# A change to a kernel

A Trainium2 kernel in raw Bass for eight cores. Each change is traced through the code before it is run; then its result is given, and at the end why.

## The inputs

From the reference program:

~~~python
D_MODEL = 1024
BATCH = 16
SEQ = 256
DEPTH = 2
DEC_BATCH = 4
DEC_SEQ = 2048
PAST_LEN = 512
GRID_W = 64
N_HEADS = 8
N_KV_HEADS = 2
HEAD_DIM = 64
GQA_GROUP = N_HEADS // N_KV_HEADS
ATTN_WIDTH = N_HEADS * HEAD_DIM
KV_WIDTH = N_KV_HEADS * HEAD_DIM
WINDOW = 128
BLOCK = 128
ROPE_BASE = 10000.0
CONV_WIDTH = 512
CHUNK = 128
GMLP_WIDTH = 1024
GMLP_GROUPS = 8
GMLP_GROUP_DIM = GMLP_WIDTH // GMLP_GROUPS
D_FF = 2816
EPS = 1e-6
NEG_INF = -1e30
N_EVEN = (DEPTH + 1) // 2
N_ODD = DEPTH // 2
N_ATTN_LAYERS = N_EVEN
EVEN_IN_WIDTH = ATTN_WIDTH + 2 * KV_WIDTH + 3 * CONV_WIDTH
kernel_name = 'hybrid_prefix_diffusion_step'
def setup_inputs(seed: int = 0) -> dict:
    key = jax.random.key(seed)
    ks = jax.random.split(key, 24)
    def nrm(k, shape, scale):
        return jax.random.normal(k, shape, jnp.float32) * scale
    D = D_MODEL
    return {
        'x_prompt': nrm(ks[0], (BATCH, SEQ, D), 1.0),
        'x_sample': nrm(ks[1], (DEC_BATCH, DEC_SEQ, D), 1.0),
        'cache_k': nrm(ks[2], (DEC_BATCH, N_ATTN_LAYERS, PAST_LEN, N_KV_HEADS, HEAD_DIM), 1.0),
        'cache_v': nrm(ks[3], (DEC_BATCH, N_ATTN_LAYERS, PAST_LEN, N_KV_HEADS, HEAD_DIM), 1.0),
        'c': nrm(ks[4], (DEC_BATCH, D), 1.0),
        'c_ctx': nrm(ks[5], (D,), 1.0),
        'ada_w': nrm(ks[6], (DEPTH, D, 6 * D), 0.5 * D ** -0.5),
        'ada_b': nrm(ks[7], (DEPTH, 6 * D), 0.02),
        'norm_mix_g': 1.0 + nrm(ks[8], (DEPTH, D), 0.05),
        'norm_ffn_g': 1.0 + nrm(ks[9], (DEPTH, D), 0.05),
        'w_in_even': nrm(ks[10], (N_EVEN, D, EVEN_IN_WIDTH), D ** -0.5),
        'q_norm_g': 1.0 + nrm(ks[11], (N_EVEN, HEAD_DIM), 0.05),
        'k_norm_g': 1.0 + nrm(ks[12], (N_EVEN, HEAD_DIM), 0.05),
        'sink_logit': nrm(ks[13], (N_EVEN, N_HEADS), 0.5),
        'short_conv_w': nrm(ks[14], (N_EVEN, 3, CONV_WIDTH), 3 ** -0.5),
        'w_out_even': nrm(ks[15], (N_EVEN, ATTN_WIDTH + CONV_WIDTH, D), (ATTN_WIDTH + CONV_WIDTH) ** -0.5),
        'w_in_odd': nrm(ks[16], (N_ODD, D, 2 * GMLP_WIDTH), D ** -0.5),
        'gmlp_norm_g': 1.0 + nrm(ks[17], (N_ODD, GMLP_WIDTH), 0.05),
        'w_spatial': nrm(ks[18], (N_ODD, GMLP_GROUPS, CHUNK, CHUNK), 0.5 * CHUNK ** -0.5),
        'b_spatial': 1.0 + nrm(ks[19], (N_ODD, GMLP_GROUPS, CHUNK), 0.1),
        'w_out_odd': nrm(ks[20], (N_ODD, GMLP_WIDTH, D), GMLP_WIDTH ** -0.5),
        'w_up': nrm(ks[21], (DEPTH, D, 2 * D_FF), D ** -0.5),
        'ffn_conv_w': nrm(ks[22], (DEPTH, 3, 2 * D_FF), 3 ** -0.5),
        'w_down': nrm(ks[23], (DEPTH, D_FF, D), D_FF ** -0.5),
    }
~~~

## The kernel

This version passes the check below. Parts that the changes do not touch are left out, as marked.

~~~python
import math
from collections import deque
from contextlib import ExitStack
import numpy as np
import concourse.bass as bass
import concourse.mybir as mybir
from concourse.bass_utils import run_bass_kernel_spmd
F32 = mybir.dt.float32
BF16 = mybir.dt.bfloat16
U8 = mybir.dt.uint8
AF = mybir.ActivationFunctionType
ALU = mybir.AluOpType
ENGINES = ("pe", "act", "dve", "pool", "sp")
class Acc:
    __slots__ = ("ap", "parts")
    def __init__(self, ap, parts):
        self.ap = ap
        self.parts = parts
    def sub(self, ap):
        return Acc(ap, self.parts)
class T:
    def __init__(self, handle, name, shape, lo=None, hi=None, psum=False):
        self.h = handle
        self.name = name
        self.shape = tuple(shape)
        self.psum = psum
        self.lo = lo
        self.hi = hi
        self.alias = []
        self.ents = []
        self.seen = {}
        self.last = -1
# ... lines 33 to 52 left out
    def whole(self):
        return self[tuple(slice(None) for _ in self.shape)]
def dram(ap):
    return Acc(ap, [])
def _overlap(b1, b2):
    for (l1, h1), (l2, h2) in zip(b1, b2):
        if h1 <= l2 or h2 <= l1:
            return False
    return True
def _covers(b1, b2):
    for (l1, h1), (l2, h2) in zip(b1, b2):
        if l1 > l2 or h1 < h2:
            return False
    return True
class Op:
    __slots__ = ("idx", "eng", "emit", "deps", "is_dma", "sig", "sem", "semval", "waits")
    def __init__(self, idx, eng, emit, is_dma):
        self.idx = idx
        self.eng = eng
        self.emit = emit
        self.deps = set()
        self.is_dma = is_dma
        self.sig = False
        self.sem = None
        self.semval = None
        self.waits = None
class Prog:
    def __init__(self, nc):
        self.nc = nc
        self.ops = []
        self.final_dmas = []
        self.tiles = []
    def place(self, name, shape, dt, base, off, limit):
        size = 4 if dt is F32 else 2
        for s in shape[1:]:
            size *= s
        assert off % 32 == 0 and off + size <= limit, (name, off, size, limit)
        t = T(self.nc.alloc_sbuf_tensor_at(name, list(shape), dt, offset=base + off), name, shape, off, off + size)
        for o in self.tiles:
            if o.lo < t.hi and t.lo < o.hi:
                o.alias.append(t)
                t.alias.append(o)
        self.tiles.append(t)
        return t
    def _inherit(self, t):
        for o in t.alias:
# ... lines 99 to 113 left out
            t.seen[o.name] = o.last
    def add(self, eng, emit, reads=(), writes=(), is_dma=False, after=()):
        op = Op(len(self.ops), eng, emit, is_dma)
        self.ops.append(op)
        for a in after:
            op.deps.add(a.idx)
        rd, wr = [], []
        for a in reads:
            for (t, box) in a.parts:
                (wr if t.psum else rd).append((t, box))
        for a in writes:
            wr.extend(a.parts)
        for (t, _) in rd + wr:
            self._inherit(t)
        for (t, b) in rd:
            for (box, oi, isw) in t.ents:
                if isw and _overlap(box, b):
                    op.deps.add(oi)
            t.ents.append((b, op.idx, False))
        for (t, b) in wr:
            keep = []
            for ent in t.ents:
                box, oi, isw = ent
                if oi == op.idx:
                    keep.append(ent)
                    continue
                if _overlap(box, b):
                    op.deps.add(oi)
                    if _covers(b, box):
                        continue
                keep.append(ent)
            keep.append((b, op.idx, True))
            t.ents = keep
        for (t, _) in rd + wr:
            t.last = op.idx
        op.deps.discard(op.idx)
        return op
    def mm(self, out, lhsT, rhs, start=True, stop=True, **kw):
        return self.add("pe", lambda e: e.matmul(out.ap, lhsT.ap, rhs.ap, start=start, stop=stop, **kw),
                        reads=[lhsT, rhs], writes=[out])
    def transpose(self, out, in_, ident):
        return self.add("pe", lambda e: e.transpose(out.ap, in_.ap, ident.ap),
                        reads=[in_, ident], writes=[out])
    def act(self, out, in_, func, bias=None, scale=None, accum_out=None):
        reads = [in_]
        kw = {}
        if bias is not None:
            if isinstance(bias, Acc):
                reads.append(bias)
                kw["bias"] = bias.ap
            else:
                kw["bias"] = bias
        if scale is not None:
            if isinstance(scale, Acc):
                reads.append(scale)
                kw["scale"] = scale.ap
            else:
                kw["scale"] = scale
        writes = [out]
        if accum_out is not None:
            writes.append(accum_out)
            kw["accum_out"] = accum_out.ap
        return self.add("act", lambda e: e.activation(out.ap, in_.ap, func, **kw), reads=reads, writes=writes)
    def tt(self, eng, out, in0, in1, op):
        return self.add(eng, lambda e: e.tensor_tensor(out.ap, in0.ap, in1.ap, op), reads=[in0, in1], writes=[out])
    def ts(self, eng, out, in0, s1, s2, op0, op1=None):
        reads = [in0]
        a1, a2 = s1, s2
        if isinstance(s1, Acc):
            reads.append(s1)
            a1 = s1.ap
        if isinstance(s2, Acc):
            reads.append(s2)
            a2 = s2.ap
        if op1 is None:
            return self.add(eng, lambda e: e.tensor_scalar(out.ap, in0.ap, a1, a2, op0), reads=reads, writes=[out])
        return self.add(eng, lambda e: e.tensor_scalar(out.ap, in0.ap, a1, a2, op0, op1), reads=reads, writes=[out])
    def stt(self, eng, out, in0, scalar, in1, op0, op1):
        reads = [in0, in1]
        sc = scalar
        if isinstance(scalar, Acc):
            reads.append(scalar)
            sc = scalar.ap
        return self.add(eng, lambda e: e.scalar_tensor_tensor(out.ap, in0.ap, sc, in1.ap, op0, op1),
                        reads=reads, writes=[out])
    def copy(self, eng, out, in_):
        if eng == "act":
            return self.add(eng, lambda e: e.copy(out.ap, in_.ap), reads=[in_], writes=[out])
        return self.add(eng, lambda e: e.tensor_copy(out.ap, in_.ap), reads=[in_], writes=[out])
    def recip(self, out, in_):
        return self.add("dve", lambda e: e.reciprocal(out.ap, in_.ap), reads=[in_], writes=[out])
    def memset(self, eng, out, val):
        return self.add(eng, lambda e: e.memset(out.ap, val), writes=[out])
    def dma(self, q, out, in_, final=False, after=()):
        op = self.add(q, lambda e: e.dma_start(out.ap, in_.ap), reads=[in_], writes=[out], is_dma=True, after=after)
        if final:
            self.final_dmas.append(op)
        return op
# ... lines 212 to 273 left out
    def emit_engine(self, eng_name, e):
        ops = self.ops
        for op in self.per_eng[eng_name]:
            if op.idx in self.pre_wait:
                s, v = self.pre_wait[op.idx]
                e.wait_ge(s, v)
            for d in op.waits:
                p = ops[d]
                e.wait_ge(p.sem, p.semval)
            ins = op.emit(e)
            if op.sig:
                ins.then_inc(op.sem, 16 if op.is_dma else 1)
        if eng_name == "sp":
            for op in self.final_dmas:
                e.wait_ge(op.sem, op.semval)
# ... lines 289 to 291 left out
        def _(e):
            prog.emit_engine("sp", e)
        @block.tensor
        def _(e):
            prog.emit_engine("pe", e)
        @block.scalar
        def _(e):
            prog.emit_engine("act", e)
        @block.vector
        def _(e):
            prog.emit_engine("dve", e)
        @block.gpsimd
        def _(e):
            prog.emit_engine("pool", e)
D = 1024
KC = 8
EPS = 1e-6
DFF = 2816
NFC = 22
NS_IN = 1281
NPR = 256
XW = 1672
C_SA = 1
C_SB = 771
C_P = 1158
PST = 257
USABLE = 212800
class Tok:
    def __init__(self, name, c0, n, cond, pair=False, hc0=None):
        self.name = name
        self.c0 = c0
        self.n = n
        self.cond = cond
        self.pair = pair
        self.hc0 = c0 if hc0 is None else hc0
def cols(t, k, tok, base=None):
    c0 = tok.c0 if base is None else base
    if tok.pair:
        acc = t[:, k, c0:c0 + PST + NPR]
        v = t.h[:, k, c0:c0 + 2 * PST].rearrange("p (a c) -> p a c", a=2)[:, :, 0:NPR]
        return acc.sub(v)
    return t[:, k, c0:c0 + tok.n]
def flat(t, tok):
    acc = t[:, 0:tok.n]
    if tok.pair:
        return acc.sub(t.h[:, 0:2 * NPR].rearrange("p (a c) -> p a c", a=2))
    return acc
def slab_cols(s):
    j0 = 4 * s
    j1 = min(j0 + 4, NFC)
    return j0, j1
def build():
    nc = bass.Bass("TRN2", target_bir_lowering=False)
    def din(name, shape):
        return nc.dram_tensor(name, list(shape), F32, kind="ExternalInput")
    def dout(name, shape):
        return nc.dram_tensor(name, list(shape), F32, kind="ExternalOutput")
# ... lines 349 to 375 left out
    P = Prog(nc)
    es = ExitStack()
    with es:
        arena = es.enter_context(nc.sbuf_tensor("arena", [128, USABLE], U8))
        base = 16512
        sems = {}
        for e in ("pe", "act", "dve", "pool"):
            sems[e] = es.enter_context(nc.semaphore("s_" + e))
        for e, n in (("sp", 16), ("pool", 12)):
            sems["dma_" + e] = [es.enter_context(nc.semaphore(f"d_{e}{i}")) for i in range(n)]
        ps_all = es.enter_context(nc.psum_tensor("ps_b", [128, 8, 512], F32))
# ... lines 387 to 389 left out
        held = set()
        def bank(hold=False):
            ids = pool_banks[0]
            while True:
                i = ids[bank_rr[0] % len(ids)]
                bank_rr[0] += 1
                if i not in held:
                    break
            if hold:
                held.add(i)
            return banks[i]
        def release(b):
            held.discard(banks.index(b))
        def use_banks(ids):
            pool_banks[0] = list(ids)
        cur = [0]
        def al(name, shape, dt=F32):
            size = 4 if dt is F32 else 2
            for s_ in shape[1:]:
                size *= s_
            t = P.place(name, shape, dt, base, cur[0], USABLE)
            cur[0] += -(-size // 32) * 32
            return t
        xT = al("xT", [128, KC, XW])
        hT = al("hT", [128, KC, XW], BF16)
# ... lines 415 to 426 left out
        SL = cur[0]
        PB = SL + 49152
# ... lines 429 to 443 left out
            def __getitem__(self, idx):
                return self.t[:, self.off:self.off + self.n].sub(self.ap[idx])
        sv = {}
        o_ = 0
        for nm, shp in (("cond", [KC, 2]), ("adab", [2, 48]), ("gmix", [2, KC]), ("gffn", [2, KC]), ("qkg", [4]),
                        ("scw", [4, 3]), ("fcw", [2, 2 * NFC, 3]), ("sink", [2, 4]), ("_pad", [16])):
            sv[nm] = View(small, o_, shp)
            o_ += sv[nm].n
        SMALL_N = o_
        def sl(name, shape, off, dt=BF16):
            return P.place(name, shape, dt, base, SL + off, PB)
        def pb(name, shape, off, dt=F32):
            return P.place(name, shape, dt, base, PB + off, USABLE)
        w_qkv = sl("w_qkv", [128, KC, 768], 0)
        w_cj = [sl(f"w_cj{i}", [128, KC, 384], 12288 + 6144 * i) for i in range(3)]
        cosT = sl("cosT", [128, NS_IN], 30720)
        sinT = sl("sinT", [128, NS_IN], 33312)
        h_sx = sl("h_sx", [128, KC, 129], 35904)
        x_sx = sl("x_sx", [128, KC, 129], 40960, F32)
        ada_b = sl("ada_b", [128, KC, 512], 40960)
        ada_a = sl("ada_a", [128, KC, 512], 32768)
        S = [sl("S0", [128, KC, 1024], 0), sl("S1", [128, KC, 1024], 16384), sl("S2", [128, KC, 1024], 32768)]
        ada_f = [pb(f"ada_f{i}", [128, 2, KC, 512], 16384 * i, BF16) for i in range(2)]
        mixT = pb("mixT", [128, KC, XW], 0, BF16)
        KT = pb("KT", [128, 1804], 26752, BF16)
        V1 = pb("V1", [128, 15, 2, 65], 30368, BF16)
        KcT = pb("KcT", [128, 512], 34272, BF16)
        Vc = pb("Vc", [128, 4, 2, 65], 35296, BF16)
        masks = pb("masks", [128, 2, 512], 36352, BF16)
        den = [pb(f"den{i}", [128, 2, 4], 38400 + 32 * i) for i in range(2)]
        sq0 = pb("sq0", [128, KC, 385], 38528, BF16)
        rs0 = [pb(f"rs0_{i}", [128, 385], 44704 + 1568 * i) for i in range(2)]
        tm0 = [pb("tm0_0", [128, 385], 48800), pb("tm0_1", [128, 385], 50848),
               pb("tm0_2", [128, 385], 74208), pb("tm0_3", [128, 385], 75776)]
        knf = pb("knf", [128, 512], 48800)
# ... lines 479 to 484 left out
        PT = [pb(f"PT{i}", [128, 2, 512], 52896 + 2048 * i, BF16) for i in range(4)]
        ON = [pb(f"ON{i}", [128, 4, 2, 64], 61088 + 1024 * i, BF16) for i in range(2)]
# ... lines 487 to 490 left out
        tf0 = [pb(f"tf0_{i}", [128, 456], 62240 + 1824 * i) for i in range(6)]
        n1_sq = sl("n1_sq", [128, KC, 384], 32768)
        n1_rs = [sl(f"n1_rs{i}", [128, 384], 38912 + 1536 * i, F32) for i in range(3)]
        n1_tm = [sl(f"n1_tm{i}", [128, 384], 43520 + 1536 * i, F32) for i in range(3)]
# ... lines 495 to 502 left out
        sqg = pb("sqg", [128, KC, 385], 59520, BF16)
        rsg = [pb(f"rsg{i}", [128, 385], 65696 + 1568 * i) for i in range(3)]
        tmg = [pb(f"tmg{i}", [128, 385], 70400 + 1568 * i) for i in range(4)]
# ... lines 506 to 508 left out
        SA0 = Tok("sa0", C_SA, 384, 0)
        SA1 = Tok("sa1", C_SA + 384, 384, 0)
        SB = Tok("sb", C_SB, 385, 0)
        PP = Tok("p", C_P, 512, 1, pair=True)
        P0 = Tok("p0", C_P, NPR, 1)
        P1 = Tok("p1", C_P + PST, NPR, 1)
        SX = Tok("sx", 0, 129, 0)
        def mod_ap(l, m, k, j):
            return modv[:, l, m * KC + k:m * KC + k + 1, j]
        def ada_half(l, m, hf, wt, b):
            for fc in range(4):
                for k in range(KC):
                    P.mm(b[:, 2 * fc:2 * fc + 2], wt(k, fc), scb[:, k, :], start=(k == 0), stop=(k == KC - 1))
            c0 = m * KC + 4 * hf
            for j in range(2):
                src = b[:, 0:8].sub(b.h[:, 0:8].rearrange("p (c j) -> p c j", j=2)[:, :, j])
                P.tt("dve", modv[:, l, c0:c0 + 4, j], src, sv["adab"][:, l, c0:c0 + 4], ALU.add)
        def ada_gmod(l, which):
            gt = sv["gmix"] if which == 0 else sv["gffn"]
            for j in range(2):
                sc = modv[:, l, (1 + 3 * which) * KC:(2 + 3 * which) * KC, j]
                P.stt("dve", gmod[:, l, which, :, j], sc, 1.0, gt[:, l, :], ALU.add, ALU.mult)
        def nrm_sq(src, tok, sq):
            n = tok.n
            P.act(sq[:, :, 0:n], src[:, :, tok.c0:tok.c0 + n], AF.Square)
        def nrm_mm(tok, sq, b):
            n = tok.n
            for k in range(KC):
                P.mm(b[:, 0:n], ones_bf[:, :], sq[:, k, 0:n], start=(k == 0), stop=(k == KC - 1))
        def nrm_rs(tok, b, rs):
            n = tok.n
            P.act(rs[:, 0:n], b[:, 0:n], AF.Ln, bias=epst[:, 0:1], scale=1.0 / D)
            P.act(rs[:, 0:n], rs[:, 0:n], AF.Exp, scale=-0.5)
        def nrm_ab(l, which, tok, src, dst, rs, tms, hbase=None, light=False):
            n = tok.n
            j = tok.cond
            h0 = tok.c0 if hbase is None else hbase
            def a(k):
                eng = "pool" if light or k % 2 == 1 else "dve"
                P.tt(eng, tms[k % len(tms)][:, 0:n], src[:, k, tok.c0:tok.c0 + n], rs[:, 0:n], ALU.mult)
            def b(k):
                tm = tms[k % len(tms)]
                h_ = dst[:, k, h0:h0 + n]
                g_ = gmod[:, l, which, k:k + 1, j]
                s_ = mod_ap(l, 3 * which, k, j)
                if light or k % 2 == 0:
                    P.act(h_, tm[:, 0:n], AF.Identity, bias=s_, scale=g_)
                else:
                    P.ts("dve", h_, tm[:, 0:n], g_, s_, ALU.mult, ALU.add)
            out = [lambda: a(0), lambda: a(1)]
            for k in range(2, KC):
                out.append(lambda k=k: (a(k), b(k - 2)))
            return out + [lambda: b(KC - 2), lambda: b(KC - 1)]
        def nop():
            return None
        def norm_list(l, which, toks, src, dst, sq, rss, tms, hbases=None, light=False, lag=2, joint=False):
            items = []
            bs = {}
            def mm_(i):
                bs[i] = bank(hold=True)
                nrm_mm(toks[i], sq, bs[i])
            def rs_(i):
                nrm_rs(toks[i], bs[i], rss[i])
                release(bs[i])
            for i, tok in enumerate(toks):
                items.append(lambda i=i: nrm_sq(src, toks[i], sq))
                items += [nop] * (lag - 1)
                items.append(lambda i=i: (mm_(i), rs_(i) if joint else None))
            if not joint:
                items.append(lambda: [rs_(i) for i in range(len(toks))])
            for i, tok in enumerate(toks):
                items += nrm_ab(l, which, tok, src, dst, rss[i], tms, None if hbases is None else hbases[i], light)
            return items
        def dup(dst, src):
            P.copy("pool", hT[:, :, dst:dst + 1], hT[:, :, src:src + 1])
        def oproj(slab, srcT, tok, o, l, gate_m, b, kn=KC):
            n = tok.n
            for k in range(KC):
                P.mm(flat(b, tok), slab[:, k, o * 128:(o + 1) * 128], cols(srcT, k, tok), start=(k == 0), stop=(k == KC - 1))
            P.stt("dve", cols(xT, o, tok), flat(b, tok), mod_ap(l, gate_m, o, tok.cond), cols(xT, o, tok), ALU.mult, ALU.add)
        P.memset("dve", epst.whole(), EPS)
        P.memset("dve", nhalf.whole(), -0.5)
# ... lines 591 to 600 left out
        def ada_first(m, hf, after=()):
            return P.dma("pool", ada_f[1 - m][:, hf], dram(ada_src[:, 0, m, hf]), after=after)
# ... lines 603 to 611 left out
        cnv_src = d_cnv.ap().rearrange("p j (k c) -> p j k c", k=KC)
# ... lines 613 to 618 left out
        side = deque()
        def run_side(n):
            for _ in range(n):
                if side:
                    side.popleft()()
        tms8 = tm0 + qk_t2 + qk_t3
        def pre(tok, rs):
            nrm_sq(xT, tok, sq0)
            b_ = bank(hold=True)
            nrm_mm(tok, sq0, b_)
            nrm_rs(tok, b_, rs)
            release(b_)
        def pre_a(tok, rs):
            for k in range(KC):
                P.tt("pool" if k % 3 == 2 else "dve", tms8[k][:, 0:384], xT[:, k, tok.c0:tok.c0 + 384], rs[:, 0:384], ALU.mult)
        def pre_b(tok, hf):
            for k in range(4 * hf, 4 * hf + 4):
                h_ = hT[:, k, tok.c0:tok.c0 + 384]
                if k % 2 == 0:
                    P.act(h_, tms8[k][:, 0:384], AF.Identity, bias=mod_ap(0, 0, k, 0), scale=gmod[:, 0, 0, k:k + 1, 0])
                else:
                    P.ts("dve", h_, tms8[k][:, 0:384], gmod[:, 0, 0, k:k + 1, 0], mod_ap(0, 0, k, 0), ALU.mult, ALU.add)
        def first_half(m, hf):
            wt = ada_f[1 - m]
            ada_half(0, m, hf, lambda k, fc: wt[:, hf, k, fc * 128:(fc + 1) * 128], bank())
        pre(SA0, rs0[0])
        pre_a(SA0, rs0[0])
        first_half(1, 0)
        pre(SA1, rs0[1])
        first_half(1, 1)
        ada_gmod(0, 0)
        for hf in range(2):
            first_half(0, hf)
            pre_b(SA0, hf)
        pre_a(SA1, rs0[1])
        for hf in range(2):
            pre_b(SA1, hf)
        dup(770, 768)
        P.memset("dve", mixT[:, :, 1156:1158], 0.0)
        P.memset("pool", V1.whole(), 1.0)
        P.memset("pool", Vc.whole(), 1.0)
        qk_pending = deque()
        qk_it = [0]
        def qk_main(src, tok, c, t0):
            it = qk_it[0] % 2
            qk_it[0] += 1
            n = tok.n
            bz = bank(hold=t0 is None)
            for k in range(KC):
                P.mm(flat(bz, tok), w_qkv[:, k, c * 128:(c + 1) * 128], cols(src, k, tok), start=(k == 0), stop=(k == KC - 1))
            P.act(qk_sq[it][:, 0:n], bz[:, 0:n], AF.Square)
            gc = 0 if c < 4 else 1
            if t0 is not None:
                P.copy("act", qk_zb[it][:, 0:n], bz[:, 0:n])
                P.stt("dve", qk_t2[it][:, 0:n], bz[:, 0:n], qkg[:, gc:gc + 1], cosT[:, t0:t0 + n], ALU.mult, ALU.mult)
            qk_pending.append((it, tok, c, t0, bz))
        def qk_rest():
            if not qk_pending:
                return
            it, tok, c, t0, bz = qk_pending.popleft()
            n = tok.n
            gc = 0 if c < 4 else 1
            b2 = bank()
            P.mm(b2[:, 0:n], bones_bf[:, :], qk_sq[it][:, 0:n])
            rs = qk_rs[it]
            P.act(rs[:, 0:n], b2[:, 0:n], AF.Ln, bias=epst[:, 0:1], scale=1.0 / 64)
            P.act(rs[:, 0:n], rs[:, 0:n], AF.Exp, scale=-0.5)
            if t0 is not None:
                b3 = bank()
                P.mm(b3[:, 0:n], rmat_bf[:, :], qk_zb[it][:, 0:n])
                P.stt("dve", qk_t3[it][:, 0:n], b3[:, 0:n], qkg[:, 2 + gc:3 + gc], sinT[:, t0:t0 + n], ALU.mult, ALU.mult)
                P.tt("dve", qk_t2[it][:, 0:n], qk_t2[it][:, 0:n], qk_t3[it][:, 0:n], ALU.add)
                if c < 4:
                    dst = cols(mixT, c, tok)
                elif tok is SX:
                    dst = KT[:, XW:XW + n]
                else:
                    dst = KT[:, tok.c0:tok.c0 + n]
                P.tt("pool", dst, qk_t2[it][:, 0:n], rs[:, 0:n], ALU.mult)
            else:
                release(bz)
                if c < 4:
                    P.stt("dve", cols(mixT, c, tok), flat(bz, tok), qkg[:, gc:gc + 1], flat(rs, tok), ALU.mult, ALU.mult)
                else:
                    P.stt("dve", knf[:, 0:n], bz[:, 0:n], qkg[:, gc:gc + 1], rs[:, 0:n], ALU.mult, ALU.mult)
                    kv = KT[:, C_P:C_P + PST + NPR].sub(
                        KT.h[:, C_P:C_P + 2 * PST].rearrange("p (a c) -> p a c", a=2)[:, :, 0:NPR])
                    P.copy("pool", kv, flat(knf, tok))
                    P.dma("sp", dram(d_nk.ap()), knf.whole(), final=True)
        def v_unit(src, c0, nt, vb, pblk=None):
            bz = bank()
            for k in range(KC):
                P.mm(bz[0:nt, 0:128], src[:, k, c0:c0 + nt], w_qkv[:, k, 640:768], start=(k == 0), stop=(k == KC - 1))
            bv = bz[0:nt, 0:128].sub(bz.h[0:nt, 0:128].rearrange("p (h d) -> p h d", h=2))
            P.copy("act", V1[0:nt, vb, :, 0:64], bv)
            if pblk is not None:
                P.copy("dve", vst[0:nt, pblk, :], bz[0:nt, 0:128])
        cv_it = [0]
        WIN = [(1, 383), (384, 385), (771, 450), (1221, 450)]
        def conv_parts(j, wi):
            c0, n = WIN[wi]
            wt = w_cj[j if j < 3 else 1]
            it = cv_it[0] % 2
            cv_it[0] += 1
            m_, a_ = cv_m[it], cv_a[it]
            def mm3(bi):
                b = bank()
                for k in range(KC):
                    P.mm(b[:, 0:n + 2], wt[:, k, bi * 128:(bi + 1) * 128], hT[:, k, c0 - 1:c0 + n + 1],
                         start=(k == 0), stop=(k == KC - 1))
                return b
            scw = sv["scw"]
            def p0():
                b = mm3(2)
                P.copy("act", m_[:, 0:n + 2], b[:, 0:n + 2])
            def p1():
                b = mm3(1)
                P.tt("dve", m_[:, 0:n + 2], b[:, 0:n + 2], m_[:, 0:n + 2], ALU.mult)
            def p2():
                b = mm3(0)
                P.act(a_[:, 0:n], m_[:, 1:n + 1], AF.Identity, scale=scw[:, j, 1:2])
                P.stt("dve", a_[:, 0:n], m_[:, 0:n], scw[:, j, 0:1], a_[:, 0:n], ALU.mult, ALU.add)
                P.stt("dve", a_[:, 0:n], m_[:, 2:n + 2], scw[:, j, 2:3], a_[:, 0:n], ALU.mult, ALU.add)
                P.tt("dve", mixT[:, 4 + j, c0:c0 + n], b[:, 1:n + 1], a_[:, 0:n], ALU.mult)
            return [p0, p1, p2]
        def step(q, cv=None, ns=1):
            parts = deque(conv_parts(*cv)) if cv is not None else deque()
            if parts:
                parts.popleft()()
                run_side(ns)
            if q is not None:
                qk_main(*q)
                run_side(ns)
            if parts:
                parts.popleft()()
                run_side(ns)
            if len(qk_pending) > 1 or (q is None and qk_pending):
                qk_rest()
            if parts:
                parts.popleft()()
        def v_units(src, c0, vb, n, ns):
            for b_ in range(n):
                v_unit(src, c0 + 128 * b_, 128, vb + b_)
                run_side(ns)
        ada_ld = deque([(0, m, hf) for m in (2, 3, 4, 5) for hf in range(2)] + [(1, m, hf) for m in range(6) for hf in range(2)])
        ada_in = {}
        def ada_issue(buf):
            if ada_ld and buf.name not in ada_in:
                l, m, hf = ada_ld.popleft()
                P.dma("pool", buf.whole(), dram(ada_src[:, l, m, hf]))
                ada_in[buf.name] = (l, m, hf, buf)
        def ada_use(buf, b):
            if buf.name in ada_in:
                l, m, hf, bf = ada_in.pop(buf.name)
                ada_half(l, m, hf, lambda k, fc: bf[:, k, fc * 128:(fc + 1) * 128], b)
                if hf == 1 and m in (1, 4):
                    ada_gmod(l, 0 if m == 1 else 1)
        P.dma("sp", x_sx.whole(), dram(d_x4.ap()), after=[lx2])
        P.dma("sp", xT[:, :, 1158:1671], dram(d_x3.ap()))
        step((hT, SA0, 4, 0))
        step((hT, SA0, 0, 0))
        for j in range(1, 3):
            P.dma("pool", w_cj[j].whole(), dram(cnv_src[:, j]))
        P.dma("pool", ident_bf.whole(), dram(d_cst.ap()[:, 1, :]))
        for c in (1, 2, 3):
            step((hT, SA0, c, 0))
        v_units(hT, 1, 0, 3, 1)
        step((hT, SA1, 4, 384))
        side.extend(norm_list(0, 0, [SB], xT, hT, sq0, [rs0[0]], tm0))
        side.append(lambda: dup(769, 771))
        step((hT, SA1, 0, 384), (0, 0))
        step((hT, SA1, 1, 384))
        step((hT, SA1, 2, 384), (1, 0))
        side.extend(norm_list(0, 0, [SX], x_sx, h_sx, sq0, [rs0[1]], tm0))
        side.append(lambda: P.copy("pool", hT[:, :, 1156:1157], h_sx[:, :, 1:2]))
        step((hT, SA1, 3, 384))
        v_units(hT, 385, 3, 3, 1)
        step(None, (2, 0), 2)
        run_side(99)
        def ada_stage1():
            ada_use(ada_b, bank())
            ada_issue(ada_b)
        ada_issue(ada_b)
        side.extend(norm_list(0, 0, [P0, P1], xT, hT, sq0, rs0, tm0))
        step((hT, SB, 4, 768))
        step((hT, SB, 0, 768))
        step((hT, SB, 1, 768), (0, 1))
        step((hT, SB, 2, 768))
        ada_stage1()
        step((hT, SB, 3, 768), (1, 1))
        step((h_sx, SX, 4, 1152))
        v_units(hT, 771, 6, 3, 1)
        v_unit(h_sx, 0, 128, 9)
        run_side(1)
        v_unit(h_sx, 128, 1, 10)
        ada_stage1()
        step(None, (2, 1), 3)
        run_side(99)
        step((hT, PP, 4, None), (1, 2))
        step((hT, PP, 0, None), (1, 3))
        P.dma("pool", w_cj[1].whole(), dram(cnv_src[:, 3]))
        ada_stage1()
        step((hT, PP, 1, None), (0, 2))
        step((hT, PP, 2, None), (0, 3))
        ada_stage1()
        step((hT, PP, 3, None))
        for pb_ in range(4):
            v_unit(hT, (C_P if pb_ < 2 else C_P + PST) + 128 * (pb_ % 2), 128, 11 + pb_, pb_)
        qk_rest()
        P.dma("sp", dram(d_nv.ap()), vst.whole(), final=True)
        P.dma("pool", KcT.whole(), dram(d_ck.ap()))
        for h in range(2):
            P.dma("pool", Vc[:, :, h, 0:64], dram(d_cv.ap()[:, :, h, :]))
        P.dma("pool", masks.whole(), dram(d_msk.ap()))
        S_woe = S[0]
        P.dma("pool", S_woe.whole(), dram(d_woe.ap().rearrange("p (k c) -> p k c", k=KC)))
        P.act(srow[0:1, :, :, 64], sv["sink"][0:1, :, :], AF.Exp)
        step(None, (2, 2))
        ada_stage1()
        step(None, (2, 3))
        use_banks([7])
        def kcol(kb):
            return 1 + 128 * kb if kb < 6 else (771 + 128 * (kb - 6) if kb < 9 else XW + 128 * (kb - 9))
        units = []
        it = 0
        for ps_ in range(2):
# ... lines 845 to 862 left out
        def at_S(i):
            it_, q0, qn, qw, ki, nk, kt, kc0, vt, vb, kn, mk = units[i]
            sp_ = 2 * (i % 2)
            for h in range(2):
                hs = slice(h * 64, (h + 1) * 64)
                Sb = banks[sp_ + h]
                so = Sb[0:kn, 0:4 * qn].sub(Sb.h[0:kn, 0:4 * qn].rearrange("p (a c) -> p a c", a=4))
                P.mm(so, kt[hs, kc0:kc0 + kn], mixT[hs, 0:4, q0:q0 + qn])
        def at_E(i):
            it_, q0, qn, qw, ki, nk, kt, kc0, vt, vb, kn, mk = units[i]
            sp_ = 2 * (i % 2)
            pt = PT[i % 4]
            src = Acc(ps_all[0:kn, sp_:sp_ + 2, 0:4 * qn], banks[sp_][:, :].parts + banks[sp_ + 1][:, :].parts)
            P.act(pt[0:kn, :, 0:4 * qn], src, AF.Exp)
            if mk is not None:
                for h in range(2):
                    P.tt("dve", pt[0:kn, h, :], pt[0:kn, h, :], masks[0:kn, mk, :], ALU.mult)
        def at_PV(i):
            it_, q0, qn, qw, ki, nk, kt, kc0, vt, vb, kn, mk = units[i]
            pt = PT[i % 4]
            for h in range(2):
                O = banks[4 + (2 * it_ + h) % 3]
# ... lines 885 to 891 left out
            if ki == nk - 1:
                dn, on = den[it_ % 2], ON[it_ % 2]
                for h in range(2):
                    O = banks[4 + (2 * it_ + h) % 3]
# ... lines 896 to 900 left out
        def at_T(i):
# ... lines 902 to 907 left out
            for c in range(4):
                P.transpose(tb[:, :].sub(tv[:, c * 128:c * 128 + qn]),
                            on[0:qn, c, :, :].sub(on.h[0:qn, c, :, :].rearrange("p h d -> p (h d)")),
                            ident_bf[0:qn, 0:qn])
            P.copy("dve", mixT[:, 0:4, q0:q0 + qw],
                   tb[:, :].sub(tv[:, 0:512].rearrange("p (a c) -> p a c", a=4)[:, :, 0:qw]))
        fill = deque()
        for wi in (3, 2, 1, 0):
            fill.extend(conv_parts(3, wi))
        def op_items(slab, srcT, tok, l):
            return [lambda o=o: oproj(slab, srcT, tok, o, l, 2, bank()) for o in range(KC)]
        last_of = {}
        for i, u in enumerate(units):
            last_of[u[0]] = i
        def ready_p():
            fill.extend(op_items(S_woe, mixT, PP, 0))
            fill.append(lambda: side.extend(norm_list(0, 1, [P0, P1], xT, hT, sq0, rs0, tm0, joint=True)))
        def ready_sb():
            fill.extend(op_items(S_woe, mixT, SB, 0))
            fill.append(lambda: side.extend(norm_list(0, 1, [SB], xT, hT, sq0, [rs0[0]], tm0, joint=True) + [lambda: dup(769, 771)]))
        def ready_sa1():
            fill.extend(op_items(S_woe, mixT, SA1, 0))
            fill.append(lambda: side.extend(norm_list(0, 1, [SA1], xT, hT, sq0, [rs0[1]], tm0, joint=True) + [lambda: dup(770, 768)]))
        add_after = {last_of[3]: ready_p, last_of[it_of[6]]: ready_sb, last_of[it_of[3]]: ready_sa1}
        wup_src = d_wup.ap()
        def wup_issue(l, s, slot):
            j0, j1 = slab_cols(s)
            w = 256 * (j1 - j0)
            P.dma("pool", slot[:, :, 0:w], dram(wup_src[:, l, 8192 * s:8192 * s + 8 * w].rearrange("p (k c) -> p k c", k=KC)))
        NU = len(units)
        ada_n = [0]
        def ada_turn():
            abuf = (ada_b, ada_a)[ada_n[0] % 2]
            ada_n[0] += 1
            ada_use(abuf, bank())
            ada_issue(abuf)
        def ada_ok(i):
            return True
        def do_fill():
            if fill:
                fill.popleft()()
        for i in range(NU + 3):
            if i < NU:
# ... lines 951 to 999 left out
        def ffn_rest(pend):
            if pend:
                tg_, tv_, n, act, j, off = pend.pop()
                P.act(tg_[:, 0:n], tg_[:, 0:n], AF.Silu)
                P.tt("pool", act[:, j, off:off + n], tg_[:, 0:n], tv_[:, 0:n], ALU.mult)
# ... lines 1005 to 1048 left out
        WA = [(1, 384, 0), (385, 384, 384)]
# ... lines 1050 to 1052 left out
        def hook00(s, ui):
            if fq and not (s == 0 and ui < 1):
                fq.popleft()()
            if ui == 2 and (ada_in or ada_ld):
                ada_turn()
        def nxt00(s):
            if s == 1:
                wup_issue(0, 1, S[0])
# ... lines 1061 to 1066 left out
        fq.extend(norm_list(1, 0, [SB3, P0, P1], xT, hT, n1_sq, n1_rs, n1_tm, light=True))
        wio_src = d_wio.ap().rearrange("p u (k c) -> p u k c", k=KC)
        def hook01(s, ui):
            for _ in range(1 + ui % 2):
                if s >= 1 and fq:
                    fq.popleft()()
        def nxt01(s):
            if s == 1:
                P.dma("pool", S[0].whole(), dram(wio_src[:, 1]))
            elif s == 2:
                assert not fq
                P.dma("pool", S[2].whole(), dram(d_woo.ap().rearrange("p (k c) -> p k c", k=KC)))
        ffn_pass(0, WA, act0, tf0, wdn0, [(SA0, 0, False), (SA1, 384, False)], False, nxt01, hook01, nohook,
                 lambda: P.dma("pool", S[1].whole(), dram(wio_src[:, 0])))
        while fq:
# ... lines 1082 to 1086 left out
        SBU = Tok("sbu", C_SB, 258, 0)
        SBN = Tok("sbn", C_SB, 257, 0)
        def u_group(o, tok):
            b = bank()
            for k in range(KC):
                P.mm(flat(b, tok), slabU[:, k, o * 128:(o + 1) * 128], cols(hT, k, tok), start=(k == 0), stop=(k == KC - 1))
            P.act(cols(uT, o, tok), flat(b, tok), AF.Gelu_apprx_tanh)
        nq = deque(norm_list(1, 0, [SA1, SA0], xT, hT, sqg, rsg[0:2], tmg, lag=3))
        for o in range(KC):
            for tok in (PP, SBU):
                u_group(o, tok)
                for _ in range(2):
                    if nq:
                        nq.popleft()()
        while nq:
            nq.popleft()()
        def g_a(c0, cp):
            gv_, ssq_, vn_ = gv[cp % 2], ssq[cp % 4], vn[cp % 2]
# ... lines 1105 to 1110 left out
            P.memset("pool", ssq_[:, 0:1], 0.0)
            P.act(junk[:, :], gv_[:, :], AF.Square, accum_out=ssq_[:, 0:1])
            P.ts("pool", ssq_[:, 0:1], ssq_[:, 0:1], 1.0 / D, EPS, ALU.mult, ALU.add)
            P.tt("pool", ssq_[:, 1:2], ssq_[:, 0:1], nhalf[:, 0:1], ALU.pow)
            P.stt("dve", vn_[:, :], gv_[:, :], ssq_[:, 1:2], gvn[:, :], ALU.mult, ALU.mult)
        def g_b(c0, m, cp):
            vn_ = vn[cp % 2]
            for gh in range(2):
# ... lines 1119 to 1126 left out
                uv = uT[:, gh * 4:gh * 4 + 4, c0:c0 + m]
                P.tt("pool", uv, uv, tview, ALU.mult)
        chunks = [(C_P, 128), (C_P + 128, 128), (C_P + PST, 128), (C_P + PST + 128, 128)]
        chunks += [(kcol(cb), 2 if cb == 8 else 128) for cb in (8, 7, 6, 5, 4, 3, 2, 1, 0)]
        ng = deque()
        def n2_list(toks, rss, hbases, light=False):
            return norm_list(1, 1, toks, xT, hT, sqg, rss, tmg, hbases, light, lag=3)
        zeros = [lambda cz=cz: P.memset("pool", hT[:, :, cz:cz + 1], 0.0) for cz in (1028, 1285, 1542)]
        ngp = lambda: ng.extend(zeros + n2_list([P0, P1], rsg[0:2], [1029, 1286]))
        ngb = lambda: ng.extend(n2_list([SBN], [rsg[2]], [C_SB]) + [lambda: dup(769, 771)])
        nga = lambda: ng.extend(n2_list([SA1], [rsg[0]], [385]) + [lambda: dup(770, 768)])
        fill.extend([lambda o=o: u_group(o, SA1) for o in range(KC)])
        fill.extend([lambda o=o: u_group(o, SA0) for o in range(KC)])
        fill.append(lambda: wup_issue(1, 0, S[1]))
        gready = {4: lambda: fill.extend(op_items(slabO, uT, PP, 1) + [ngp]),
                  7: lambda: fill.extend(op_items(slabO, uT, SBU, 1) + [ngb]),
                  10: lambda: fill.extend(op_items(slabO, uT, SA1, 1) + [nga])}
        per = [2, 2, 2, 2, 2, 2, 2, 2, 2, 3, 3, 3, 4, 4]
        NC_ = len(chunks)
        for i in range(NC_ + 1):
            def slot(n):
                for _ in range(n):
                    if fill:
                        fill.popleft()()
                    if ng:
                        ng.popleft()()
# ... lines 1153 to 1173 left out
        fq.extend(n2_list([SA0], [rsg[1]], [C_SA], light=True))
        def hook10(s, ui):
            for _ in range(1 + ui % 2):
                if fq and not (s == 0 and ui < 1):
                    fq.popleft()()
        def nxt10(s):
            if s == 1:
                wup_issue(1, 1, S[0])
        def store(o, tok):
            if tok is PP:
                P.dma("sp", dram(d_yp.ap()[:, o, :].rearrange("p (a c) -> p a c", a=2)), cols(xT, o, tok), final=True)
            else:
                t0 = {"sa0": 0, "sa1": 384, "sbo": 768}[tok.name]
                P.dma("sp", dram(d_ys.ap()[:, o, t0:t0 + tok.n]), cols(xT, o, tok), final=True)
        SBO = Tok("sbo", C_SB, 256, 0)
# ... lines 1189 to 1196 left out
_CACHE = {}
def _consts():
# ... lines 1199 to 1211 left out
    masks = np.stack([np.tile(m_prev, (1, 4)), np.tile(m_next, (1, 4))], axis=1)
# ... lines 1213 to 1226 left out
def _fm(x):
    n = x.shape[0]
    return np.ascontiguousarray(x.T.reshape(KC, 128, n).transpose(1, 0, 2))
def _slab(w, kc):
    return np.ascontiguousarray(w.reshape(kc, 128, w.shape[1]).transpose(1, 0, 2))
def kernel(x_prompt, x_sample, cache_k, cache_v, c, c_ctx, ada_w, ada_b, norm_mix_g, norm_ffn_g,
# ... lines 1233 to 1236 left out
    c, c_ctx, ada_w, ada_b = f(c), f(c_ctx), f(ada_w), f(ada_b)
# ... lines 1238 to 1241 left out
    def fm(v, nchunk):
        return np.ascontiguousarray(f(v).reshape(nchunk, 128).T)
# ... lines 1244 to 1265 left out
    def swap(g):
        return g.reshape(2, 2, 16)[:, ::-1].reshape(64)
    qg, kg = f(q_norm_g)[0], f(k_norm_g)[0]
    qkg = np.stack([np.tile(v, 2) for v in (qg, kg, swap(qg), swap(kg))], axis=1)
# ... lines 1270 to 1279 left out
    def variant(mirror):
        tap = [2, 1, 0] if mirror else [0, 1, 2]
        scw = scw_n[tap].reshape(3, 4, 128).transpose(2, 1, 0)
        fcw = fcw_n[:, tap].reshape(2, 3, 44, 128).transpose(3, 0, 2, 1)
        w = wsp[:, ::-1, ::-1] if mirror else wsp
        w_sT = np.ascontiguousarray(w.transpose(2, 0, 1))
        b = bspn[:, ::-1] if mirror else bspn
        bsp = np.ascontiguousarray(np.broadcast_to(b[None], (128, 8, 128)))
        return scw, fcw, {"w_sT": w_sT, "bsp": bsp}
# ... lines 1289 to 1301 left out
        scw, fcw, vm = var[1 if mirror else 0]
# ... lines 1303 to 1326 left out
        sl = slice(None, None, -1) if core % 2 == 1 else slice(None)
# ... lines 1328 to 1337 left out
~~~

## The check

Each version is built for the chip and then run in the instruction-level simulator with its race detector on. The run must end, and the outputs must be finite and agree with the reference within bounds. A version can fail by a data race, a semaphore race, a deadlock, NaN or inf, wrong values, a read of memory that it has not written, or a refusal by the build. The simulator fills memory that was never written with NaN and refuses most reads of bytes that still belong to an earlier tile.

## Change 1, to the kernel above

~~~diff
--- before.py
+++ after.py
@@ -459,7 +459,6 @@
         cosT = sl("cosT", [128, NS_IN], 30720)
         sinT = sl("sinT", [128, NS_IN], 33312)
         h_sx = sl("h_sx", [128, KC, 129], 35904)
-        x_sx = sl("x_sx", [128, KC, 129], 40960, F32)
         ada_b = sl("ada_b", [128, KC, 512], 40960)
         ada_a = sl("ada_a", [128, KC, 512], 32768)
         S = [sl("S0", [128, KC, 1024], 0), sl("S1", [128, KC, 1024], 16384), sl("S2", [128, KC, 1024], 32768)]
@@ -469,6 +468,7 @@
         V1 = pb("V1", [128, 15, 2, 65], 30368, BF16)
         KcT = pb("KcT", [128, 512], 34272, BF16)
         Vc = pb("Vc", [128, 4, 2, 65], 35296, BF16)
+        x_sx = pb("x_sx", [128, KC, 129], 34272)
         masks = pb("masks", [128, 2, 512], 36352, BF16)
         den = [pb(f"den{i}", [128, 2, 4], 38400 + 32 * i) for i in range(2)]
         sq0 = pb("sq0", [128, KC, 385], 38528, BF16)
@@ -528,9 +528,9 @@
             for j in range(2):
                 sc = modv[:, l, (1 + 3 * which) * KC:(2 + 3 * which) * KC, j]
                 P.stt("dve", gmod[:, l, which, :, j], sc, 1.0, gt[:, l, :], ALU.add, ALU.mult)
-        def nrm_sq(src, tok, sq):
+        def nrm_sq(src, tok, sq, k0=0, k1=KC):
             n = tok.n
-            P.act(sq[:, :, 0:n], src[:, :, tok.c0:tok.c0 + n], AF.Square)
+            P.act(sq[:, k0:k1, 0:n], src[:, k0:k1, tok.c0:tok.c0 + n], AF.Square)
         def nrm_mm(tok, sq, b):
             n = tok.n
             for k in range(KC):
@@ -561,7 +561,7 @@
             return out + [lambda: b(KC - 2), lambda: b(KC - 1)]
         def nop():
             return None
-        def norm_list(l, which, toks, src, dst, sq, rss, tms, hbases=None, light=False, lag=2, joint=False):
+        def norm_list(l, which, toks, src, dst, sq, rss, tms, hbases=None, light=False, lag=2, joint=False, sqn=2):
             items = []
             bs = {}
             def mm_(i):
@@ -571,7 +571,9 @@
                 nrm_rs(toks[i], bs[i], rss[i])
                 release(bs[i])
             for i, tok in enumerate(toks):
-                items.append(lambda i=i: nrm_sq(src, toks[i], sq))
+                w_ = KC // sqn
+                for p_ in range(sqn):
+                    items.append(lambda i=i, p_=p_: nrm_sq(src, toks[i], sq, w_ * p_, w_ * (p_ + 1)))
                 items += [nop] * (lag - 1)
                 items.append(lambda i=i: (mm_(i), rs_(i) if joint else None))
             if not joint:
@@ -734,11 +736,11 @@
             def p1():
                 b = mm3(1)
                 P.tt("dve", m_[:, 0:n + 2], b[:, 0:n + 2], m_[:, 0:n + 2], ALU.mult)
+                P.ts("pool", a_[:, 0:n], m_[:, 1:n + 1], scw[:, j, 1:2], None, ALU.mult)
+                P.stt("pool", a_[:, 0:n], m_[:, 0:n], scw[:, j, 0:1], a_[:, 0:n], ALU.mult, ALU.add)
+                P.stt("pool", a_[:, 0:n], m_[:, 2:n + 2], scw[:, j, 2:3], a_[:, 0:n], ALU.mult, ALU.add)
             def p2():
                 b = mm3(0)
-                P.act(a_[:, 0:n], m_[:, 1:n + 1], AF.Identity, scale=scw[:, j, 1:2])
-                P.stt("dve", a_[:, 0:n], m_[:, 0:n], scw[:, j, 0:1], a_[:, 0:n], ALU.mult, ALU.add)
-                P.stt("dve", a_[:, 0:n], m_[:, 2:n + 2], scw[:, j, 2:3], a_[:, 0:n], ALU.mult, ALU.add)
                 P.tt("dve", mixT[:, 4 + j, c0:c0 + n], b[:, 1:n + 1], a_[:, 0:n], ALU.mult)
             return [p0, p1, p2]
         def step(q, cv=None, ns=1):
@@ -779,6 +781,7 @@
         step((hT, SA0, 0, 0))
         for j in range(1, 3):
             P.dma("pool", w_cj[j].whole(), dram(cnv_src[:, j]))
+        ada_issue(ada_b)
         P.dma("pool", ident_bf.whole(), dram(d_cst.ap()[:, 1, :]))
         for c in (1, 2, 3):
             step((hT, SA0, c, 0))
@@ -789,8 +792,6 @@
         step((hT, SA1, 0, 384), (0, 0))
         step((hT, SA1, 1, 384))
         step((hT, SA1, 2, 384), (1, 0))
-        side.extend(norm_list(0, 0, [SX], x_sx, h_sx, sq0, [rs0[1]], tm0))
-        side.append(lambda: P.copy("pool", hT[:, :, 1156:1157], h_sx[:, :, 1:2]))
         step((hT, SA1, 3, 384))
         v_units(hT, 385, 3, 3, 1)
         step(None, (2, 0), 2)
@@ -798,30 +799,31 @@
         def ada_stage1():
             ada_use(ada_b, bank())
             ada_issue(ada_b)
-        ada_issue(ada_b)
         side.extend(norm_list(0, 0, [P0, P1], xT, hT, sq0, rs0, tm0))
         step((hT, SB, 4, 768))
         step((hT, SB, 0, 768))
         step((hT, SB, 1, 768), (0, 1))
+        ada_stage1()
         step((hT, SB, 2, 768))
+        step((hT, SB, 3, 768), (1, 1), 2)
+        v_units(hT, 771, 6, 3, 2)
         ada_stage1()
-        step((hT, SB, 3, 768), (1, 1))
+        step(None, (2, 1), 2)
+        run_side(99)
+        side.extend(norm_list(0, 0, [SX], x_sx, h_sx, sq0, [rs0[1]], tm0))
+        side.append(lambda: P.copy("pool", hT[:, :, 1156:1157], h_sx[:, :, 1:2]))
+        step((hT, PP, 4, None), (1, 3), 2)
+        step((hT, PP, 0, None), (0, 3), 2)
+        step((hT, PP, 1, None), (2, 3), 2)
+        run_side(99)
+        ada_stage1()
+        step((hT, PP, 2, None), (1, 2))
+        P.dma("pool", w_cj[1].whole(), dram(cnv_src[:, 3]))
+        step((hT, PP, 3, None), (0, 2))
         step((h_sx, SX, 4, 1152))
-        v_units(hT, 771, 6, 3, 1)
+        ada_stage1()
         v_unit(h_sx, 0, 128, 9)
-        run_side(1)
         v_unit(h_sx, 128, 1, 10)
-        ada_stage1()
-        step(None, (2, 1), 3)
-        run_side(99)
-        step((hT, PP, 4, None), (1, 2))
-        step((hT, PP, 0, None), (1, 3))
-        P.dma("pool", w_cj[1].whole(), dram(cnv_src[:, 3]))
-        ada_stage1()
-        step((hT, PP, 1, None), (0, 2))
-        step((hT, PP, 2, None), (0, 3))
-        ada_stage1()
-        step((hT, PP, 3, None))
         for pb_ in range(4):
             v_unit(hT, (C_P if pb_ < 2 else C_P + PST) + 128 * (pb_ % 2), 128, 11 + pb_, pb_)
         qk_rest()
@@ -835,7 +837,6 @@
         P.act(srow[0:1, :, :, 64], sv["sink"][0:1, :, :], AF.Exp)
         step(None, (2, 2))
         ada_stage1()
-        step(None, (2, 3))
         use_banks([7])
         def kcol(kb):
             return 1 + 128 * kb if kb < 6 else (771 + 128 * (kb - 6) if kb < 9 else XW + 128 * (kb - 9))
@@ -921,13 +922,13 @@
             last_of[u[0]] = i
         def ready_p():
             fill.extend(op_items(S_woe, mixT, PP, 0))
-            fill.append(lambda: side.extend(norm_list(0, 1, [P0, P1], xT, hT, sq0, rs0, tm0, joint=True)))
+            fill.append(lambda: side.extend(norm_list(0, 1, [P0, P1], xT, hT, sq0, rs0, tm0, joint=True, sqn=4)))
         def ready_sb():
             fill.extend(op_items(S_woe, mixT, SB, 0))
-            fill.append(lambda: side.extend(norm_list(0, 1, [SB], xT, hT, sq0, [rs0[0]], tm0, joint=True) + [lambda: dup(769, 771)]))
+            fill.append(lambda: side.extend(norm_list(0, 1, [SB], xT, hT, sq0, [rs0[0]], tm0, joint=True, sqn=4) + [lambda: dup(769, 771)]))
         def ready_sa1():
             fill.extend(op_items(S_woe, mixT, SA1, 0))
-            fill.append(lambda: side.extend(norm_list(0, 1, [SA1], xT, hT, sq0, [rs0[1]], tm0, joint=True) + [lambda: dup(770, 768)]))
+            fill.append(lambda: side.extend(norm_list(0, 1, [SA1], xT, hT, sq0, [rs0[1]], tm0, light=True) + [lambda: dup(770, 768)]))
         add_after = {last_of[3]: ready_p, last_of[it_of[6]]: ready_sb, last_of[it_of[3]]: ready_sa1}
         wup_src = d_wup.ap()
         def wup_issue(l, s, slot):
@@ -1091,7 +1092,7 @@
             for k in range(KC):
                 P.mm(flat(b, tok), slabU[:, k, o * 128:(o + 1) * 128], cols(hT, k, tok), start=(k == 0), stop=(k == KC - 1))
             P.act(cols(uT, o, tok), flat(b, tok), AF.Gelu_apprx_tanh)
-        nq = deque(norm_list(1, 0, [SA1, SA0], xT, hT, sqg, rsg[0:2], tmg, lag=3))
+        nq = deque(norm_list(1, 0, [SA1, SA0], xT, hT, sqg, rsg[0:2], tmg, lag=5))
         for o in range(KC):
             for tok in (PP, SBU):
                 u_group(o, tok)
@@ -1130,7 +1131,7 @@
         chunks += [(kcol(cb), 2 if cb == 8 else 128) for cb in (8, 7, 6, 5, 4, 3, 2, 1, 0)]
         ng = deque()
         def n2_list(toks, rss, hbases, light=False):
-            return norm_list(1, 1, toks, xT, hT, sqg, rss, tmg, hbases, light, lag=3)
+            return norm_list(1, 1, toks, xT, hT, sqg, rss, tmg, hbases, light, lag=5)
         zeros = [lambda cz=cz: P.memset("pool", hT[:, :, cz:cz + 1], 0.0) for cz in (1028, 1285, 1542)]
         ngp = lambda: ng.extend(zeros + n2_list([P0, P1], rsg[0:2], [1029, 1286]))
         ngb = lambda: ng.extend(n2_list([SBN], [rsg[2]], [C_SB]) + [lambda: dup(769, 771)])
~~~

### Trace

1. The hunks, in order.
 - `x_sx` moves from the slab region (SL+40960) to `pb("x_sx", [128, KC, 129], 34272)`, F32 by default.
 - `nrm_sq` gets a k range, and `norm_list` gets `sqn=2`, which cuts the square into pieces on ACT.
 - `conv_parts`: three tap operations move from ACT/DVE in `p2` to Pool at the end of `p1`, on `a_` and `m_`.
 - `ada_issue(ada_b)` moves forward, ahead of the `ident_bf` load.
 - The SX norm, the SX steps, the PP steps and the conv windows are reordered, and `step(None, (2, 3))` is removed.
 - `sqn=4` is set on two lists, and `ready_sa1` changes from `joint=True` to `light=True`.
 - `lag=3` becomes `lag=5` in two places.

2. Bytes of the new `x_sx`. 8*129*4 = 4128, so it covers PB+34272 to PB+38400. `V1` ends at 30368 + 15*2*65*2 = 34268, below it. `den0` starts at 38400, above it. Inside it lie `KcT` 34272..35296, `Vc` 35296..36336 (4*2*65*2 = 1040) and `masks` 36352..38400. `place` asserts 32-byte alignment (34272 = 32*1071) and the limit, both of which hold. It also registers the aliases, and the builder accepts the placement.

3. Who writes the aliased tiles, and when? `KcT` and `masks` are each loaded by `.whole()` DMAs after the PP steps, after the last `x_sx` read. `Vc` differs. Its full write is `P.memset("pool", Vc.whole(), 1.0)`, placed beside the `V1` memset and before the steps. Later only `P.dma("pool", Vc[:, :, h, 0:64], ...)` writes it. Column 64 keeps whatever lay there before.

4. Does `x_sx` land between those two writes? `P.dma("sp", x_sx.whole(), dram(d_x4.ap()), after=[lx2])` is added after the memset and before `step((hT, SA0, 4, 0))`. It writes all 4128 bytes per partition, column 64 of `Vc` included. In the old layout `x_sx` lay at SL+40960, below PB, so the ones survived. No printed line writes column 64 again. The body of `_inherit` is partly left out; if it orders aliases as its use in `add` suggests, the DMA follows the memset and the ones are lost on every schedule.

5. Is column 64 used? `srow[0:1, :, :, 64]` receives exp(sink), and `V1` is set to 1.0 before its 64 data columns are copied, so index 64 carries the softmax denominator. The body of `at_PV` is left out; `den` and the 65-wide tiles agree with that use. The cache blocks therefore add sums of P times stray x bytes.

6. What values are these? Element e of `Vc` starts 1024+2e bytes into `x_sx`. For r = 2*kb + h, column 64 is e = 65r + 64: r=0 gives 64, r=1 gives 129, r=2 gives 194, r=7 gives 519. For h=0, e is even, so the bf16 is the low half of an fp32 word. For h=1 it is the high half, an ordinary x value of either sign. A low half is mantissa noise: its bf16 exponent field is all ones about once in 256. With 4 blocks and 128 partitions there are 512 such values per core, so about two NaN or inf per core, and about sixteen over eight cores. Others reach 1e30 and beyond. A NaN in one row spoils the denominator sum of that cache block for every query of the kv head. The body of `kernel` that fills `d_x4` is partly left out; it is taken here to hold rows of x.

7. Conv taps on Pool. Does anything read PSUM? `m_`, `a_` and `scw` are on-chip tiles and the matmul output `b` is not an operand, so the Trainium skill's ban on GpSimd touching PSUM is kept. The in-place `a_` chain has equal boxes on the same partitions, so each Q7 core reads only the partitions it wrote, and `add` records the dependency besides. The next use of `m_` with the same `it` is a write through `add`, which takes the Pool reads as dependencies. The Trainium skill does not list `scalar_tensor_tensor` on Pool either way.

8. Early `ada_issue(ada_b)`. `ada_b` covers SL 40960..49152. `h_sx` ends at 35904+2064 = 37968 and `sinT` at 33312+2562 = 35874. With `x_sx` gone from there, the earlier load hits no live tile. Five `ada_stage1` calls remain, as before.

9. Reordered steps. Window 3 starts at 1221 with 450 columns and reads hT 1220..1671, so it needs P0 and P1; `run_side(99)` drains that list first. Window 2 reads 770..1221, including column 1156 from the SX copy; the second `run_side(99)` precedes `(1, 2)`. Windows (1,3) and (1,2) both precede the reload of `w_cj[1]`. Window (2,3) is done once, in the PP steps. After `step((h_sx, SX, 4, 1152))` the queue [PP3, SX] loses one entry and the later `qk_rest()` takes SX, so `KT[:, XW:]` is written.

10. Square pieces. `w_` is 4 or 2 and the pieces cover k 0..8 before `mm_`; the larger `lag` adds only `nop` items.

11. `ready_sa1` without `joint`. After `use_banks([7])` the pool is one bank. `mm_` holds bank 7 and `rs_` is now the following item. If any `bank()` call falls between them while the pool is still [7], `while True` never ends. Lines 951 to 999, which set how side and fill items interleave and when the pool widens, are left out. So this is an open possibility of a build hang, not a finding.

12. Weighing. The loss of the `Vc` ones follows from printed lines on every schedule; the bank 7 spin depends on unseen ones. Bytes from a bf16 view of fp32 low halves should give NaN or inf in the attention denominators before any value comparison. The forecast is NaN, with a build hang or finite wrong values as the alternatives.

Verdict before the run: it produces NaN or inf (chance of passing: 4 in 100).

### Result

The version was refused by the build.

~~~text
ValueError: I-14302: Engine Pool is invalid for TensorScalarPtr instruction. Must be DVE. A scalar_tensor_tensor runs only on the Vector engine (DVE), and the compiler refuses the program. Use nc.vector.scalar_tensor_tensor
  line 303, in run_prog: @block.gpsimd
  line 305, in _: prog.emit_engine("pool", e)
  line 283, in emit_engine: ins = op.emit(e)
  line 197, in <lambda>: return self.add(eng, lambda e: e.scalar_tensor_tensor(out.ap, in0.ap, sc, in1.ap, op0, op1),
~~~

## Trying a fix

The message refuses Pool as engine for `scalar_tensor_tensor` (instruction TensorScalarPtr, line 197): it must be DVE. In `p1` the change issues the first tap as `P.ts("pool", ...)`, then two `P.stt("pool", ...)`; those two lines are the fault. The `ts` before them is emitted without complaint. Both `stt` need DVE and can stay in `p1`; no other printed `stt` names Pool. A second fault waits behind this one, step 4's lost ones: `x_sx`, at PB 34272 to 38400, covers `Vc` at 35296 to 36336 and is loaded after `Vc` is set to 1.0, while the later loads fill only columns 0 to 63. One repair is to set the ones after the last read of `x_sx` and before those loads. Moving the memset keeps the new place of `x_sx`.

~~~diff
--- before.py
+++ after.py
@@ -659,5 +659,4 @@
         P.memset("dve", mixT[:, :, 1156:1158], 0.0)
         P.memset("pool", V1.whole(), 1.0)
-        P.memset("pool", Vc.whole(), 1.0)
         qk_pending = deque()
         qk_it = [0]
@@ -738,6 +737,6 @@
                 P.tt("dve", m_[:, 0:n + 2], b[:, 0:n + 2], m_[:, 0:n + 2], ALU.mult)
                 P.ts("pool", a_[:, 0:n], m_[:, 1:n + 1], scw[:, j, 1:2], None, ALU.mult)
-                P.stt("pool", a_[:, 0:n], m_[:, 0:n], scw[:, j, 0:1], a_[:, 0:n], ALU.mult, ALU.add)
-                P.stt("pool", a_[:, 0:n], m_[:, 2:n + 2], scw[:, j, 2:3], a_[:, 0:n], ALU.mult, ALU.add)
+                P.stt("dve", a_[:, 0:n], m_[:, 0:n], scw[:, j, 0:1], a_[:, 0:n], ALU.mult, ALU.add)
+                P.stt("dve", a_[:, 0:n], m_[:, 2:n + 2], scw[:, j, 2:3], a_[:, 0:n], ALU.mult, ALU.add)
             def p2():
                 b = mm3(0)
@@ -829,4 +828,5 @@
         qk_rest()
         P.dma("sp", dram(d_nv.ap()), vst.whole(), final=True)
+        P.memset("pool", Vc.whole(), 1.0)
         P.dma("pool", KcT.whole(), dram(d_ck.ap()))
         for h in range(2):
~~~

DVE takes both `stt`, and `add` orders them after the Pool multiply. The moved memset likely waits for the reads of `x_sx` through `_inherit`, and the two cache loads wait for the memset, so column 64 holds ones. No bytes are added. The main risk is step 11: without `joint`, bank 7 may be held while another `bank()` spins. Left-out places of `cv_a` are a smaller risk. A pass is more likely than not. Chance of passing: 66 in 100.

The patched version passed the check.

The run confirms that the build accepts both `stt` calls on DVE with the Pool `P.ts` kept; the patched version was not run on a chip. The patch cures the refusal and gives up two of the three taps that the change moved to Pool, while all three stay in `p1`. The memset hunk was not tested alone, so the pass does not prove that it was needed. That the moved memset waits for the reads of `x_sx` rests on `_inherit`, part of which is left out.

## Why change 1 failed

The rule that decides the case is the compiler's: `scalar_tensor_tensor` is an instruction of the Vector engine alone. `P.stt` passes on whatever engine it is given and tests nothing, so the refusal comes at emission, on any schedule. Before the change the two calls stood in `p2` under `"dve"`, which kept them legal.

On a chip. The build refuses this version, so no program exists and nothing reaches a chip.

The trace in hindsight. Step 7 stood on the right lines and passed over them. It tested PSUM access, core ownership and dependencies, then let the move stand although its last sentence had left open whether `scalar_tensor_tensor` may run on Pool at all. In the printed kernel before the change every `P.stt` call names `"dve"`, while Pool gets `P.tt`, `P.ts`, `P.copy` and `P.memset`; even `g_a`, with `P.ts("pool", ...)` and `P.tt("pool", ...)`, hands its `P.stt` to `"dve"`. That pattern should have raised the question, and a refusal at emission comes ahead of any value fault.

Steps 3 to 5 describe a likely second fault: in the printed order the `x_sx` load overwrites the ones in `Vc` column 64. The order on the engines rests on `_inherit` and the use of the column on `at_PV`, both partly left out; step 12 dropped the first condition when it said that the loss follows from printed lines on every schedule. The patched version moves the memset and so avoids it. What that fault would have produced was not run, so step 6's count of NaN values remains an estimate. Step 12's forecast of NaN was wrong, and its alternatives, a build hang or finite wrong values, left out a refusal by the build, and also a refused read of bytes that still belong to an earlier tile, which the check names. Step 11's bank 7 spin did not occur in the patched version, which keeps that list unchanged.

To carry over. When a change hands an existing operation to another engine, check that the instruction itself is allowed there before checking its operands and ordering; here `scalar_tensor_tensor` is refused on Pool.
